# A change to a kernel

A Trainium2 kernel in raw Bass. Each change is traced through the code before it is run; then its result is given, and at the end why.

## The inputs

From the reference program:

~~~python
D_MODEL = 1024
BATCH = 1
SEQ = 256
DEPTH = 1
N_META = 16
D_MIX = 2 * D_MODEL
EPS = 1e-6
HG_WIDTH = D_MIX // 2
HG_DK = 128
HG_HEADS = HG_WIDTH // 128
HG_DV = HG_WIDTH // HG_HEADS
HG_KEY = HG_HEADS * HG_DK
HG_CHUNK = 16
M2_WIDTH = D_MIX - HG_WIDTH
M2_HEADDIM = 64
M2_HEADS = M2_WIDTH // M2_HEADDIM
M2_STATE = 128
M2_GROUPS = 2
M2_HPG = M2_HEADS // M2_GROUPS
M2_GN = M2_GROUPS * M2_STATE
M2_XBC = M2_WIDTH + 2 * M2_GN
M2_CONV = 4
M2_CHUNK = 64
DT_MIN = 1e-3
DT_MAX = 1e-1
D_FF = 2816
FFN_CONV = 3
PROJ_SIZES = (HG_KEY, HG_KEY, HG_WIDTH, HG_WIDTH, M2_WIDTH, M2_XBC, M2_HEADS)
D_PROJ = sum(PROJ_SIZES)
PROJ_SPLITS = tuple(int(v) for v in np.cumsum(PROJ_SIZES)[:-1])
GRID_W = 64
CTX_LEN = 256
CONV_WIDTH = D_MODEL // 2
RET_HEADS = 4
RET_HEAD_DIM = (D_MODEL - CONV_WIDTH) // RET_HEADS
RET_WIDTH = RET_HEADS * RET_HEAD_DIM
MIX_WIDTH = CONV_WIDTH + RET_WIDTH
RET_CHUNK = 128
ROPE_BASE = 10000.0
N_EXPERTS = 16
EC_CAPACITY_FACTOR = 2
RMS_EPS = 1e-6
def setup_inputs(seed=0):
    out = dict(first_inputs(seed))
    for name, value in second_inputs(seed + 1).items():
        if name != "x":
            out[name + "_2"] = value
    return out
def setup_inputs(seed=0):
    import zlib
    import numpy as np
    out = dict(_drawn_inputs(seed))
    spreads = {}
    factors = {'hg_lb_logits': 4.429,
     'post_ffn_g_2': 4.024,
     'conv_b_2': 3.062,
     'ret_norm_g_2': 3.85,
     'b_router_2': 4.817}
    for name, (base, spread) in spreads.items():
        noise = np.random.default_rng([zlib.crc32(name.encode()), seed]).standard_normal(out[name].shape)
        drawn = base * np.exp(spread * noise) if base else spread * noise
        out[name] = jnp.asarray(drawn.astype(out[name].dtype))
    for name, factor in factors.items():
        out[name] = (out[name] * factor).astype(out[name].dtype)
    return out
~~~

## The kernel

This version passes the check below. Parts that the changes do not touch are left out, as marked.

~~~python
from contextlib import ExitStack
import numpy as np
import concourse.bass as bass
from concourse import mybir
F32 = mybir.dt.float32
F32R = mybir.dt.float32r
U32 = mybir.dt.uint32
ACT = mybir.ActivationFunctionType
ALU = mybir.AluOpType
AX = mybir.AxisListType.X
P = 128
D = 1024
KT = D // P
META, SEQ = 16, 256
T = META + SEQ
# ... lines 16 to 19 left out
HEADS = 8
# ... lines 21 to 32 left out
TQ, TF_, TI, TG, TZ, TX, TBM, TCM = 0, 8, 16, 24, 32, 40, 48, 50
NPROJ = 52
def par_rows():
    plan = [
        [("norm1", 8), ("lb0", 8), ("lb1", 8), ("hgn", 8), ("m2cw", 48), ("m2cb", 12), ("m2n", 8),
# ... lines 38 to 90 left out
        self.engine, self.sem, self.n, self.turn = engine, sem, 0, 0
# ... lines 92 to 96 left out
    def link(self, ins):
        self(ins)
        self.wait()
# ... lines 100 to 106 left out
def build(nc, a, out):
    with ExitStack() as ctx:
# ... lines 109 to 111 left out
        def ev(name):
            if name not in sems:
                sems[name] = ctx.enter_context(nc.semaphore("s_" + name))
            return sems[name]
# ... lines 116 to 133 left out
        ones1 = sb("ones1", [P, P])
        eps = sb("eps", [P, 2])
        bc = sb("bc", [P, 2, 2 * L])
        small = sb("small", [P, 256])
        wsm = sb("wsm", [P, 2, KT, 16])
        tkq = sb("tkq", [P, 3, 3, 16])
        bcast8 = sb("bcast8", [P, 40])
        ps = ctx.enter_context(nc.psum_tensor("ps", [P, 8, 512], F32))
        def xT(k):
            return hT[:, k, META:T]
        class Arena:
            def __init__(self, at):
                self.at = at
            def take(self, *shape):
                n = int(np.prod(shape))
                v = arena[:, self.at:self.at + n]
                self.at += n
                assert self.at <= WORDS, self.at
                if len(shape) == 2:
                    v = v.rearrange("p (a b) -> p a b", a=shape[0])
                if len(shape) == 3:
                    v = v.rearrange("p (a b c) -> p a b c", a=shape[0], b=shape[1])
                return v
        def cs(name, rows=P):
            at, n = CST[name]
            return cst[0:rows, at:at + n]
        ident = cs("ident")
        def pc(name, i=0, n=1):
            b, at, rows = PAR[name]
            return par[:, b * P + at + i:b * P + at + i + n]
        A = Arena(0)
        proj = A.take(NPROJ, T)
        mrow = A.take(512)
        mrow2 = Arena(RH * L + RH * 2 * L).take(512)
        x_at = A.at
        tok = A.take(3, D)
        prow = A.take(4, P)
        chan = A.take(2, T)[0:16]
        A = Arena(x_at)
        hg_B = A.take(2, 4, T)
        hg_D = A.take(2, 4, 256)
        hg_K0 = A.take(2, T)
        hg_v = A.take(3, P)
        hg_ke = A.take(2, P)
# ... lines 178 to 185 stand in the diff
        m2_x = A.take(3, 512)
        m2_b = A.take(2, P)
        m2_cb = A.take(2, P)
        m2_cb2 = A.take(16)
        m2_seg = A.take(256)
        m2P2 = A.take(4, 16)[0:16]
        m2C = A.take(4, 144)
        assert A.at <= x_at + 3 * D + 4 * P
        A = Arena(WORDS - T - 16)
        m2_halves = A.take(1, T)[0:48, 0]
        m2_pick = A.take(1, 16)[0:48, 0]
        A = Arena((TG + 4) * T)
        m2_xe = A.take(2, 512)
        m2_S = A.take(2, 512)
        m2P0 = A.take(4, P)
        m2P1 = A.take(4, P)
        assert A.at <= TX * T
        def ch(row):
            return chan[:, row, :] if row < 2 else arena[0:16, rows_at + (row - 2) * T:rows_at + (row - 1) * T]
        A = Arena(0)
        act_ = A.take(FT, L)
        fc = A.take(2, 2, L)
        A.at = FT * T + 4 * T
        dist_at = A.at
        dist = A.take(12, L)
        ctok = A.take(2, D)
        vtok = ctok.rearrange("p w (a b) -> p (w a) b", b=512).rearrange("p h (t c) -> p h t c", t=4)
        hx_at = A.at
        hx = A.take(KT, 2 * L)
        act_hi = Arena(A.at).take(FT, L)
        uhi2 = Arena(dist_at).take(KT, KEPT)
        hxhi = A.take(KT, 2 * L)
        pu = hx[:, 4:8, L:2 * L]
        rD = A.take(2, 4, L)
        A = Arena(0)
        pq = A.take(4, L)
        pk = A.take(4, 2 * L)
        pv = A.take(4, 2 * L)
        pcg = A.take(4, L)
        pb = pk[:, :, 0:L]
        pg = Arena(RH * L + RH * 2 * L).take(4, L)
        mx = Arena(RH * L).take(KT, L)
        rr = cst[:, CST["mask"][0]:CST["mask"][0] + 4 * L].rearrange("p (a b) -> p a b", a=2)
        rP_ = uT[:].rearrange("p a b -> p (a b)")[:, 0:8 * L].rearrange("p (a b c) -> p a b c", a=2, b=4)
        ry = pq
        A = Arena(0)
# ... lines 232 to 245 left out
        A = Arena(rtk_at)
# ... lines 247 to 347 left out
        def _(sp):
# ... lines 349 to 417 left out
            for i in range(12):
# ... lines 419 to 422 left out
                elif i < FIRST:
# ... lines 424 to 439 left out
        def _(pe):
# ... lines 441 to 495 left out
            def ada(n):
# ... lines 497 to 500 left out
                elif part == 0:
                    pe.wait_ge(ev("mod_done"), third)
# ... lines 503 to 523 left out
            def m2_turn(g):
# ... lines 525 to 527 left out
                    pe.wait_ge(ev("m2_out"), 4)
                for w, (t0, n) in enumerate(WINDOWS):
                    for c in range(4):
                        pe.transpose(ps[0:n, 4 + w, c * P:c * P + P], proj[:, TX + 4 * g + c, t0:t0 + n], ident)
                for w in range(2):
                    mm = pe.transpose(ps[:, 7, w * P:w * P + P], proj[:, TBM + g, w * P:w * P + P], ident)
                mm.then_inc(ev("m2_turned"), 1)
            def m2_states(g):
                pe.wait_ge(ev("m2_staged"), g + 1)
                for w in range(2):
                    s = slice(w * P, w * P + P)
                    pe.matmul(ps[:, 4, w * P:w * P + P], proj[:, TBM + g, s], proj[:, TCM + g, s], start=True, stop=True)
                pe.matmul(ps[0:16, 5, 0:16], proj[:, TBM + g, 256:T], proj[:, TCM + g, 256:T], start=True, stop=True)
                for w in range(2):
                    mm = pe.matmul(ps[:, 6 + w, :], m2_b[:, w, :], m2_xe[:, w, :], start=True, stop=True)
                mm.then_inc(ev("m2_update"), 1)
            def m2_spread(q):
                pe.wait_ge(ev("m2_group"), q // 2 + 1)
                pe.wait_ge(ev("m2_tk"), 1)
                if q % 2:
                    pe.wait_ge(ev("m2_out"), 2 * q)
                for w, (t0, n) in enumerate(WINDOWS):
                    for j in range(4):
                        hd = 4 * q + j
                        mm = pe.matmul(ps[:, (4, 5, 7)[w], j * n:j * n + n], r_(m2_pick[:, hd:hd + 1]).to_broadcast([48, P]),
                                       r_(m2_halves[:, t0:t0 + n]), start=True, stop=True)
                mm.then_inc(ev("m2_a"), 1)
            def m2_heads(q):
                pe.wait_ge(ev("m2_pc"), q + 1)
                if q:
                    pe.wait_ge(ev("m2_out"), 2 * q)
                for pair in range(2):
                    def each(product):
                        for hh in range(2):
                            j = 2 * pair + hh
                            mm = product(ps[64 * hh:64 * hh + 64, 6 + pair, :], j, slice((4 * (q % 2) + j) * M2P, (4 * (q % 2) + j + 1) * M2P))
                        return mm
                    each(lambda o, j, c: pe.matmul(o[:, 0:128], m2_x[:, 0, c], m2P0[:, j, :], start=True, stop=True))
                    each(lambda o, j, c: pe.matmul(o[:, 128:256], m2_x[:, 1, c], m2P1[:, j, :], start=True, stop=False))
                    each(lambda o, j, c: pe.matmul(o[:, 128:256], m2_S[:, 0, c], m2C[:, j, 0:128], start=False, stop=True))
                    each(lambda o, j, c: pe.matmul(o[:, 256:T], m2_x[0:16, 2, c], m2P2[:, j, :], start=True, stop=False))
                    mm = each(lambda o, j, c: pe.matmul(o[:, 256:T], m2_S[:, 1, c], m2C[:, j, 128:144], start=False, stop=True))
                    mm.then_inc(ev("m2_y"), 1)
            def hg_turn(h):
# ... lines 572 to 578 stand in the diff
                    pe.transpose(ps[0:n, 6, w * P:w * P + P], proj[:, TI + h, t0:t0 + n], ident)
                for w in range(2):
                    mm = pe.transpose(ps[:, 7, w * P:w * P + P], hg_D[:, b, 3, w * P:w * P + P], ident)
                mm.then_inc(ev("hg_turned"), 1)
                keys = [hg_K0[:, b], hg_D[:, b, 0, :], hg_D[:, b, 1, :], hg_D[:, b, 2, :]]
                for l in range(4):
                    q = hg_B[:, b, max(l - 1, 0), :]
                    for w in range(2):
                        s = slice(w * P, w * P + P)
# ... lines 588 to 594 stand in the diff
                mm.then_inc(ev("hg_update"), 1)
            def hg_out(h):
                b = h % 2
                pe.wait_ge(ev("hg_masked"), h + 1)
                pe.matmul(ps[:, 6, 0:128], hg_v[:, 0, :], hg_P[:, 0, :], start=True, stop=True)
                group([(hg_v[:, 1, :], hg_P[:, 1, :]), (hg_S[:, 0, :], hg_B[:, b, 3, 128:256])], ps[:, 6, 128:256])
                pe.matmul(ps[:, 6, 256:T], hg_v[0:16, 2, :], hg_P2[0:16, :], start=True, stop=False)
# ... lines 602 to 616 stand in the diff
                    pe.wait_ge(ev("small_loaded"), 16 * 8)
                    o = open_tile("dt")
                    done(group([(wsm[:, 0, k, :], uT[:, k, :]) for k in range(KT)], o[0:16, 0:T]))
                if j == 3:
                    pe.wait_ge(ev("par2_loaded"), 16 * sum(PAR_LOADS[1:]))
                    turn_parameters([1, 2, 3])
                if j == 16:
                    m2_turn_rows()
                if j in (17, 24):
                    m2_turn((17, 24).index(j))
                if j in (18, 25):
                    m2_states((18, 25).index(j))
                if j in (21, 23, 28, 30):
                    m2_heads((21, 23, 28, 30).index(j))
                if j in (19, 21, 26, 28):
                    m2_spread((19, 21, 26, 28).index(j))
                hgrn(j)
                if j == 50:
                    norm_sum("mz0", T, lambda k: proj[:, TX + k, :], ones4, 4)
                if j in (18, 33):
                    turn_mod((18, 33).index(j))
                o = open_tile(f"p{j}")
                if m == 0:
# ... lines 640 to 647 stand in the diff
                done(mm)
                if m == 3:
                    used()
                    if n < 8:
                        ada(n)
            def out_products(k, o, blocks, first=False, last=False):
                cb, m = divmod(k, 4)
                for n, b in enumerate(blocks):
                    half, i = divmod(b, KT)
                    if half:
                        pe.wait_ge(ev("m2_normed"), 1 + i // 4)
                    else:
                        pe.wait_ge(ev("hg_head"), i + 1)
                    weights(u_out[cb][half])
                    x = proj[:, (TZ if half else TQ) + i, KEPT0:T]
                    mm = pe.matmul(o[:, 0:KEPT], kcols(u_out[cb][half], m)[:, i, :], x,
                                   start=first and n == 0, stop=last and n == len(blocks) - 1)
                return mm
            def out_used():
                pe.nop().then_inc(ev("units_used"), 2)
            early = [open_tile(f"o{k}") for k in range(3)]
            def three(blocks, first=False, last=False):
                for k in range(3):
                    mm = out_products(k, early[k], blocks, first, last)
                return mm
            hgrn(52)
            three(range(0, 4), first=True)
# ... lines 675 to 687 stand in the diff
            out_products(3, ps[:, 3, :], [0, 1, 2, 3, 4, 5] + list(range(8, 16)), first=True)
            three([6])
            out_products(3, ps[:, 3, :], [6])
            for k in range(3):
                done(out_products(k, early[k], [7], last=True))
            out_products(3, ps[:, 3, :], [7], last=True).then_inc(ev("o3_done"), 1)
            pe.wait_ge(ev("o3_done"), 1)
            out_used()
            for k in range(4, KT):
                o = open_tile(f"o{k}")
                done(out_products(k, o, range(16), True, True))
            pe.wait_ge(ev("tiles_done"), opened[0])
            out_used()
            def last_sums(name, width, acc, last):
                o = open_tile(name)
                pe.matmul(o[:, 0:width], ones[:], acc, start=True, stop=False)
                squares[0] += 1
                pe.wait_ge(ev("squares"), squares[0])
                done(pe.matmul(o[:, 0:width], ones[:], last, start=False, stop=True))
            squares[0] += KT - 1
            pe.wait_ge(ev("norm2_sums"), 1)
            last_sums("n2", KEPT, uT[:, 0, 0:KEPT], uT[:, KT - 1, 0:KEPT])
            pe.wait_ge(ev("tiles_freed"), opened[0] - 1)
            pe.nop().then_inc(ev("out_done"), 1)
            pe.wait_ge(ev("stream_tiles"), KT + 4)
            for n in (8, 9):
                ada(n)
            def side_by_side(names, width, xhi, xlo, ready):
                tiles = [open_tile(name) for name in names]
                for k in range(KT):
                    pe.wait_ge(ev(ready), k + 1)
                    for name, o in zip(names, tiles):
                        mm = split_products(name, o[:, 0:width], xhi, xlo, first=k == 0, last=k == KT - 1, ks=[k])
                        if k == KT - 1:
                            done(mm)
            side_by_side(["f0", "f1", "f2"], KEPT, lambda k: uhi2[:, k, :], lambda k: uT[:, k, 0:KEPT], "u_tiles")
            for i in range(FT):
                for s in range(2):
                    if 2 * i + s >= 3:
                        o = open_tile(f"f{2 * i + s}")
                        done(split_products(f"f{2 * i + s}", o[:, 0:KEPT], lambda k: uhi2[:, k, :], lambda k: uT[:, k, 0:KEPT]))
                if i % 2 == 1:
                    used(2 if i == 1 else 1)
# ... lines 731 to 744 left out
            for k, i in DOWN:
# ... lines 746 to 756 left out
                elif k % 4 == 3:
# ... lines 758 to 805 left out
            def ret_mean(h, which):
# ... lines 807 to 810 left out
                pe.matmul(ps[:, 3, 0:L], ones1[:], src, start=True, stop=True).then_inc(ev("ret_mean"), 1)
# ... lines 812 to 932 left out
        def _(act):
# ... lines 934 to 950 left out
            def root(name, n, at=0, small_term=0):
                act.wait_ge(ev("tiles_done"), TN[name] + 1)
                act.activation(bc[:, 0, at:at + n], bank_of(name)[:, 0:n], ACT.Sqrt, bias=eps[:, small_term:small_term + 1]).then_inc(ev("tiles_freed"), 1)
# ... lines 954 to 966 left out
            rows("hgn", r1(a["hg_norm_w"]))
# ... lines 968 to 972 left out
            rows("cctx", a["c_ctx_2"].rearrange("(k p) -> k p", p=P))
            for k in range(KT):
                act.wait_ge(ev("stream_tiles"), k + 1)
                act.activation(uT[:, k, :], hT[:, k, :], ACT.Square).then_inc(ev("squares"), 1)
            act.wait_ge(ev("par_ready"), 1)
            act.wait_ge(ev("cond_cleared"), 1)
            st(act.activation(cond[:, :, 0], pc("c", 0, 8), ACT.Silu))
            st.link(act.activation(cond[:, :, 1], pc("cctx", 0, 8), ACT.Silu))
            act.nop().then_inc(ev("cond_ready"), 1)
            act.wait_ge(ev("lb_shift"), 1)
            act.activation(small[:, 0:16], small[:, 0:16], ACT.Exp).then_inc(ev("lb_exp"), 1)
            root("n1", T)
            def conv_silu(t):
                act.wait_ge(ev("m2_conv_sum"), t + 1)
                act.activation(proj[:, TX + t, :], m2_t[:, t % 2, :], ACT.Silu).then_inc(ev("m2_conv"), 1)
            def dt_first():
                act.wait_ge(ev("small_loaded"), 16 * 8)
                evict("dt", ch(1), T, ACT.Identity, rows=16, bias=chan[:, 0, 0:1])
                st.link(act.activation(chan[:, 0, 2:3], chan[:, 0, 1:2], ACT.Exp))
                act.wait_ge(ev("tiles_freed"), TN["dt"] + 1)
                act.nop().then_inc(ev("dt_in"), 1)
                act.wait_ge(ev("dt_abs"), 1)
                act.activation(ch(6), ch(5), ACT.Exp, scale=-1.0).then_inc(ev("dt_exp"), 1)
                act.wait_ge(ev("dt_one"), 1)
                act.activation(ch(8), ch(7), ACT.Ln).then_inc(ev("dt_log"), 1)
            def dt_end():
                act.wait_ge(ev("m2_end"), 1)
                act.activation(ch(3)[:, 0:256], ch(4)[:, 0:256], ACT.Exp).then_inc(ev("m2_end_exp"), 1)
            def m2_exp(q):
                act.wait_ge(ev("m2_a"), q + 1)
                if q:
                    act.wait_ge(ev("m2_y"), 2 * q)
                act.activation(m2C[:, :, 0:128], ps[:, 5, :].rearrange("p (h t) -> p h t", h=4), ACT.Exp).then_inc(ev("m2_ea"), 1)
                act.activation(m2C[:, :, 128:144], ps[:, 7, 0:64].rearrange("p (h t) -> p h t", h=4), ACT.Exp).then_inc(ev("m2_ea"), 1)
                for w, buf in enumerate((m2P0, m2P1, m2P2)):
                    act.wait_ge(ev("m2_seg"), 3 * q + w + 1)
                    act.activation(buf, buf, ACT.Exp).then_inc(ev("m2_seg_exp"), 1)
            def hg_log(h):
                act.wait_ge(ev("hg_f"), h + 1)
                act.activation(hg_lf, hg_f, ACT.Ln).then_inc(ev("hg_log"), 1)
            def hg_exps(h):
                b = h % 2
                act.wait_ge(ev("hg_b"), h + 1)
# ... lines 1016 to 1021 stand in the diff
            def hgrn(j):
                h = (j - 32) // 3
                if j < 32 or h >= HEADS:
# ... lines 1025 to 1040 stand in the diff
                    act.activation(proj[:, TX + 4 * g + k, :], proj[:, TZ + 4 * g + k, :], ACT.Square).then_inc(ev("squares"), 1)
            for j in range(NPROJ):
                n, m = divmod(j, 4)
                if 2 <= j <= 13:
                    conv_silu(j - 2)
                if j == 12:
                    dt_first()
                if j == 14:
                    dt_end()
                if j in (19, 21, 26, 28):
                    m2_exp((19, 21, 26, 28).index(j))
                if j == 30:
                    hg_log(0)
                    hg_exps(0)
                hgrn(j)
                if j == 49:
                    gate_squares(0)
                if j == 50:
                    root("mz0", T)
                unit_ = ORDER[n]
                fn = {0: ACT.Silu, 1: ACT.Sigmoid, 2: ACT.Copy, 3: ACT.Silu, 4: ACT.Silu}.get(unit_ // 2, ACT.Copy)
                evict(f"p{j}", proj[:, 4 * unit_ + m, :], T, fn)
                act.wait_ge(ev("tiles_freed"), TN[f"p{j}"] + 1)
                act.nop().then_inc(ev("proj_tiles"), 1)
            hgrn(52)
            gate_squares(1)
            hgrn(53)
            act.wait_ge(ev("mz1_done"), 1)
            act.activation(bc[:, 0, 0:T], ps[:, 3, 0:T], ACT.Sqrt, bias=eps[:, 0:1]).then_inc(ev("root"), 1)
            hgrn(54)
            hgrn(55)
            for k in range(KT):
                if k >= 5:
                    round_weights(f"f{k - 5}")
                act.wait_ge(ev("stream_tiles"), KT + k + 1)
                act.activation(uT[:, k, 0:KEPT], hT[:, k, KEPT0:T], ACT.Square).then_inc(ev("squares"), 1)
            root("n2", KEPT)
            act.wait_ge(ev("out_done"), 1)
            round_stream(uhi2, 1, KEPT)
            def act_round(i):
                act.wait_ge(ev("act_full"), i + 1)
                act.activation(r_(act_hi[:, i, :]), act_[:, i, :], ACT.Copy).then_inc(ev("act_hi"), 1)
            for i in range(FT):
                for s in range(2):
# ... lines 1085 to 1089 left out
                    act.activation(fc[:, i % 2, s, :], bank_of(f"f{2 * i + s}")[:, 2:KEPT], ACT.Identity, scale=pc("ffw2", m),
                                   bias=pc("ffb", m)).then_inc(ev("ffn_tap"), 1)
# ... lines 1092 to 1095 left out
                if i == 17:
                    act.wait_ge(ev("ctx_copied"), 4)
                    act.activation(hx[:, :, 0:L], hx[:, :, L:2 * L], ACT.Square).then_inc(ev("ctx_squared"), 1)
                if i == 18:
                    act.wait_ge(ev("ctx_mean"), 1)
                    act.activation(bc[:, 0, L:2 * L], ps[:, 6, 0:L], ACT.Sqrt, bias=eps[:, 0:1]).then_inc(ev("ctx_root"), 1)
                    act.wait_ge(ev("fin_squared"), 1)
                    st.link(act.activation(small[:, 216:224], small[:, 216:224], ACT.Sqrt, bias=eps[:, 0:1]))
            round_weights("d2.0")
            act_round(FT - 1)
            def stream_squares(k):
                act.wait_ge(ev("stream_tiles"), 2 * KT + k + 1)
                act.activation(hx[:, k, 0:L], xT(k), ACT.Square, scale=small[:, 216 + k:217 + k]).then_inc(ev("squares"), 1)
                act.activation(uT[:, k, 0:L], xT(k), ACT.Square).then_inc(ev("squares"), 1)
            for n, (k, i) in enumerate(DOWN):
                round_weights(f"d{k}.{i}")
                if n == 4:
                    act.wait_ge(ev("lg_abs"), 1)
                    act.activation(small[:, 40:48], small[:, 32:40], ACT.Exp, scale=-1.0).then_inc(ev("lg_exp"), 1)
                if n == 6:
                    act.wait_ge(ev("lg_one"), 1)
                    act.activation(small[:, 56:64], small[:, 48:56], ACT.Ln).then_inc(ev("lg_log"), 1)
# ... lines 1118 to 1123 left out
            for k in range(KT):
                act.wait_ge(ev("mod_scaled"), k + 1)
                act.activation(r_(hxhi[:, k, 0:L]), hx[:, k, 0:L], ACT.Identity, bias=mod[:, k, 0:1]).then_inc(ev("u_hi"), 1)
            act.activation(r_(hxhi[:, :, L:2 * L]), hx[:, :, L:2 * L], ACT.Copy).then_inc(ev("u_hi"), 1)
            def ret_powers(h):
                act.wait_ge(ev("ret_arg"), h + 1)
                st(act.activation(rD[:, h % 2, 0:2, :], rD[:, h % 2, 0:2, :], ACT.Exp))
                st(act.activation(rD[:, h % 2, 2:4, :], dist[:, 4:6, :], ACT.Exp, scale=small[:, 80 + h:81 + h]))
                st.link(act.activation(rr[:, 0, :], dist[:, 6:8, :].rearrange("p a b -> p (a b)"), ACT.Exp, scale=small[:, 84 + h:85 + h]))
                act.nop().then_inc(ev("ret_pow"), 1)
            def ret_square(h):
                act.wait_ge(ev("ret_centred"), h + 1)
                act.activation(rr[:, 1, 0:L], ry[:, h, :], ACT.Square).then_inc(ev("ret_sq"), 1)
            def ret_root(h):
# ... lines 1138 to 1140 left out
                act.activation(bc[:, 0, 0:L], ps[:, 3, 0:L], ACT.Sqrt, bias=eps[:, 0:1]).then_inc(ev("ret_mean_read"), 1)
# ... lines 1142 to 1163 left out
            for k in range(KT):
                act.wait_ge(ev("mx_tiles"), k + 1)
                act.activation(uT[:, k, 0:L], mx[:, k, :], ACT.Square).then_inc(ev("squares"), 1)
            root("n5", L)
            for k in range(KT):
                act.wait_ge(ev("x_tiles"), KT + k + 1)
                act.activation(uT[:, k, 0:L], xT(k), ACT.Square).then_inc(ev("squares"), 1)
            root("n6", L)
            for k in range(KT):
                act.wait_ge(ev("mod_scaled"), KT + k + 1)
                act.activation(h2[:, k, :], h2[:, k, :], ACT.Identity, bias=mod[:, 24 + k, 0:1]).then_inc(ev("mod_tiles"), 1)
            act.wait_ge(ev("router_steps"), 1)
            act.activation(aff[:], aff[:], ACT.Exp).then_inc(ev("soft_exp"), 1)
# ... lines 1177 to 1190 left out
            for w in range(2):
# ... lines 1192 to 1194 left out
                act.activation(ysq.rearrange("p (a b) -> p a b", a=2), ps[:, 4 + 2 * w:6 + 2 * w, :], ACT.Square,
                               accum_out=small[:, 200 + w:201 + w]).then_inc(ev("y_squared"), 1)
                act.wait_ge(ev("y_squared"), w + 1)
                act.activation(small[:, 202 + w:203 + w], small[:, 200 + w:201 + w], ACT.Sqrt, scale=1.0 / D, bias=eps[:, 0:1]).then_inc(ev("y_root"), 1)
# ... lines 1199 to 1204 left out
        def _(dve):
            st = Steps(dve, ev("dve_steps"))
            tt, ts, stt = dve.tensor_tensor, dve.tensor_scalar, dve.scalar_tensor_tensor
            roots = [0]
            def inverse_root(n):
                roots[0] += 1
                dve.wait_ge(ev("root"), roots[0])
                st.link(dve.reciprocal(bc[:, 1, 0:n], bc[:, 0, 0:n]))
            st(dve.memset(ones[:], 1.0 / D))
            st(dve.memset(ones4[:], 1.0 / 512))
            st(dve.memset(ones1[:], 1.0 / P))
            st(dve.memset(eps[:, 0:1], 1e-6))
            st(dve.memset(eps[:, 1:2], 1e-12))
# ... lines 1218 to 1227 left out
            st.link(tt(small[:, 16:24], pc("lb0", 0, 8), pc("lb1", 0, 8), ALU.max))
            st(tt(small[:, 0:8], pc("lb0", 0, 8), small[:, 16:24], ALU.subtract))
            st.link(tt(small[:, 8:16], pc("lb1", 0, 8), small[:, 16:24], ALU.subtract))
# ... lines 1231 to 1233 left out
            st.link(dve.reciprocal(small[:, 24:32], small[:, 16:24]))
# ... lines 1235 to 1237 left out
            def scaled(name, k, t0):
                n = T - t0
                stt(uT[:, k, 0:n], hT[:, k, t0:T], pc(name, k), bc[:, 1, 0:n], ALU.mult, ALU.mult).then_inc(ev("u_full"), 1)
# ... lines 1241 to 1249 left out
            def mod_add(third):
                dve.wait_ge(ev("mod_turned"), third + 1)
                tt(mod[:, 16 * third:16 * third + 16, :].rearrange("p (j b) c -> p b j c", b=4),
                   ps[:, 3, 0:32].rearrange("p (b j c) -> p b j c", b=4, j=4),
                   pc("bada", 16 * third, 16).rearrange("p (j b) -> p b j", b=4).unsqueeze(3).to_broadcast([P, 4, 4, 2]),
                   ALU.add).then_inc(ev("mod_done"), 1)
            def conv(t):
                dve.wait_ge(ev("proj_tiles"), t + 1)
                x, o = proj[:, TX + t, :], m2_t[:, t % 2, :]
# ... lines 1259 to 1262 left out
                st.link(ts(o, x, pc("m2cw", 36 + t), pc("m2cb", t), ALU.mult, ALU.add))
                for s in (1, 2, 3):
                    ins = stt(o[:, s:T], x[:, 0:T - s], pc("m2cw", 12 * (3 - s) + t), o[:, s:T], ALU.mult, ALU.add)
# ... lines 1266 to 1268 left out
            def log1p_of_exp(u, e, one, lg, tmp, ev_abs, ev_exp, ev_one, ev_log):
                st.link(stt(tmp, u, -1.0, u, ALU.mult, ALU.max))
# ... lines 1271 to 1277 left out
                st.link(dve.reciprocal(tmp, tmp))
# ... lines 1279 to 1282 left out
            def dt_rows():
                dve.wait_ge(ev("dt_in"), 1)
                log1p_of_exp(ch(1), ch(6), ch(7), ch(8), ch(5), "dt_abs", "dt_exp", "dt_one", "dt_log")
                st.link(stt(ch(1), ch(1), 0.0, ch(8), ALU.max, ALU.add))
# ... lines 1287 to 1330 left out
            def m2_scores(q):
# ... lines 1332 to 1348 left out
                st(tt(m2C, m2C, proj[:, TCM + g, 128:T].unsqueeze(1).to_broadcast([P, 4, 144]), ALU.mult))
# ... lines 1350 to 1355 left out
            def m2_outputs(q):
                for pair in range(2):
                    c = 2 * q + pair
                    dve.wait_ge(ev("m2_y"), c + 1)
                    stt(proj[:, TX + c, :], proj[:, TX + c, :], bcast8[:, c:c + 1], ps[:, 6 + pair, 0:T], ALU.mult, ALU.add).then_inc(ev("m2_out"), 1)
            def m2_gate(g):
                dve.wait_ge(ev("m2_out"), 8)
                dve.wait_ge(ev("proj_tiles"), 48 + 4 * g)
                z = proj[:, TZ + 4 * g:TZ + 4 * g + 4, :]
                tt(z, z, proj[:, TX + 4 * g:TX + 4 * g + 4, :], ALU.mult).then_inc(ev("m2_gated"), 1)
            def m2_norm(g):
                inverse_root(T)
                dve.wait_ge(ev("m2_gated"), g + 1)
                for k in range(4):
                    m = TZ + 4 * g + k
                    st(stt(proj[:, m, :], proj[:, m, :], pc("m2n", 4 * g + k), bc[:, 1, 0:T], ALU.mult, ALU.mult))
                st.wait()
                dve.nop().then_inc(ev("m2_normed"), 1)
            reset = cs("reset").rearrange("p (l t) -> p l t", l=4)
            mask = cs("mask").bitcast(U32).rearrange("p (l r) -> p l r", l=4)
            def hg_cumulate(h):
                b = h % 2
                dve.wait_ge(ev("proj_tiles"), 16 if h < 4 else 32)
                st.link(ts(hg_f, proj[:, h + TF_, :], oml[:, h:h + 1], lb[:, h:h + 1], ALU.mult, ALU.add))
                dve.nop().then_inc(ev("hg_f"), 1)
                st(ts(hg_k, hg_f, -1.0, 1.0, ALU.mult, ALU.add))
                dve.wait_ge(ev("hg_log"), h + 1)
                for l in range(4):
                    st(dve.tensor_tensor_scan(hg_B[:, b, l, :], reset[:, l, :], hg_lf, 0.0, ALU.mult, ALU.add))
                st.wait()
                for l, w in enumerate(LEVELS):
                    B = hg_B[:, b, l, 0:256].rearrange("p (c w) -> p c w", w=w)
                    st(tt(hg_D[:, b, l, :].rearrange("p (c w) -> p c w", w=w),
                          B[:, :, w - 1:w].to_broadcast([P, 256 // w, w]), B, ALU.subtract))
                st.wait()
                dve.nop().then_inc(ev("hg_b"), 1)
            def hg_decay(h):
                b = h % 2
                dve.wait_ge(ev("hg_exp"), h + 1)
                st(dve.tensor_copy(small[:, 120 + b:121 + b], hg_B[:, b, 3, 255:256]))
                st(tt(hg_K0[:, b], hg_K0[:, b], hg_k, ALU.mult))
                st(tt(hg_D[:, b], hg_D[:, b], hg_k[:, 0:256].unsqueeze(1).to_broadcast([P, 4, 256]), ALU.mult))
                st.wait()
                dve.wait_ge(ev("proj_tiles"), 24 if h < 4 else 40)
                st.link(tt(hg_B[:, b], hg_B[:, b], proj[:, h + TQ, :].unsqueeze(1).to_broadcast([P, 4, T]), ALU.mult))
                dve.nop().then_inc(ev("hg_staged"), 1)
            def hg_values(h):
                dve.wait_ge(ev("hg_turned"), h + 1)
                st(dve.tensor_copy(hg_v[:, 0:2, :], ps[:, 6, 0:256].rearrange("p (w c) -> p w c", w=2)))
                st(dve.tensor_copy(hg_v[0:16, 2, :], ps[0:16, 6, 256:384]))
                st.wait()
                dve.nop().then_inc(ev("hg_v"), 1)
            def hg_mask(h):
                dve.wait_ge(ev("hg_scores"), h + 1)
                for l in range(4):
                    st.link(dve.copy_predicated(hg_P, mask[:, l, :].unsqueeze(1).to_broadcast([P, 2, P]),
                                                ps[:, 4 + l // 2, (l % 2) * 256:(l % 2) * 256 + 256].rearrange("p (w r) -> p w r", w=2)))
                st.link(dve.copy_predicated(hg_P2[0:16, :], mask[0:16, 0, 0:16], ps[0:16, 6, 384:400]))
            def hg_states(h):
                dve.wait_ge(ev("hg_update"), h + 1)
# ... lines 1416 to 1428 stand in the diff
                    return
# ... lines 1430 to 1442 stand in the diff
                if 1 <= j <= 12:
                    conv(j - 1)
                if j in (16, 32):
                    mod_row((16, 32).index(j))
                if j in (19, 34):
                    mod_add((19, 34).index(j))
                if j == 4:
                    dve.wait_ge(ev("par_turned"), 2)
                    for b in (1, 2, 3):
                        st(dve.tensor_copy(par[:, b * P:b * P + PAR_ROWS[b]], ps[:, 4, b * P:b * P + PAR_ROWS[b]]))
                    st.wait()
                if j == 12:
                    dt_rows()
                if j == 16:
                    m2_tokens()
                if j in (17, 24):
                    m2_stage((17, 24).index(j))
                if j in (18, 25):
                    m2_masks((18, 25).index(j))
                if j in (21, 23, 28, 30):
                    m2_outputs((21, 23, 28, 30).index(j))
                if j in (19, 21, 26, 28):
                    m2_scores((19, 21, 26, 28).index(j))
                if j == 30:
                    dve.wait_ge(ev("m2_out"), 8)
                    st(dve.memset(hg_P, 0.0))
                    st.link(dve.memset(hg_P2, 0.0))
                    hg_cumulate(0)
                    hg_decay(0)
                hgrn(j)
                if j == 48:
                    m2_gate(0)
            m2_gate(1)
            hgrn(52)
            m2_norm(0)
            hgrn(53)
            hgrn(54)
            m2_norm(1)
            hgrn(55)
            def add_tile(name, k, t0):
                if name == "o3":
                    dve.wait_ge(ev("o3_done"), 1)
                    st.link(tt(hT[:, k, t0:T], hT[:, k, t0:T], ps[:, 3, 0:T - t0], ALU.add))
                    dve.nop().then_inc(ev("stream_tiles"), 1)
# ... lines 1487 to 1512 left out
            for i in range(FT):
                for s in range(2):
# ... lines 1515 to 1517 left out
                    st.link(stt(o, x[:, 1:L + 1], pc("ffw01", 44 + m), o, ALU.mult, ALU.add))
                    st.link(stt(o, x[:, 0:L], pc("ffw01", m), o, ALU.mult, ALU.add))
# ... lines 1520 to 1529 left out
                if i == 13:
                    tt(small[:, 216:224], pc("fin", 0, 8), pc("fin", 0, 8), ALU.mult).then_inc(ev("fin_squared"), 1)
                if i == 18:
                    for c in range(2):
                        st(stt(gain[:, :, c], mod[:, 8:16, c], 1.0, pc("prem", 0, 8), ALU.add, ALU.mult))
                    st.wait()
                    st(tt(small[:, 208:216], gain[:, :, 0], pc("fin", 0, 8), ALU.mult))
            act_rest(FT - 1)
            def ret_args(h):
# ... lines 1539 to 1541 left out
                st.link(stt(rD[:, h % 2, 0:2, :], dist[:, 2:4, :], small[:, 84 + h:85 + h], rD[:, h % 2, 0:2, :], ALU.mult, ALU.add))
# ... lines 1543 to 1545 left out
            st.link(stt(small[:, 80:88], lgt, 0.0, small[:, 56:64], ALU.min, ALU.subtract))
            def context_rows():
                dve.wait_ge(ev("ctx_root"), 1)
                st.link(dve.reciprocal(bc[:, 1, L:2 * L], bc[:, 0, L:2 * L]))
                for k in range(KT):
                    st(stt(hx[:, k, L:2 * L], hx[:, k, L:2 * L], gain[:, k, 1:2], bc[:, 1, L:2 * L], ALU.mult, ALU.mult))
# ... lines 1552 to 1565 left out
            for k in range(KT + 1):
                if k < KT:
                    stt(hx[:, k, 0:L], xT(k), small[:, 208 + k:209 + k], bc[:, 1, 0:L], ALU.mult, ALU.mult).then_inc(ev("mod_scaled"), 1)
                if k:
                    dve.wait_ge(ev("u_hi"), KT + k)
                    x = hx[:, k - 1, 0:L]
                    stt(r_(x), x, mod[:, k - 1, 0:1], f_(hxhi[:, k - 1, 0:L]), ALU.add, ALU.subtract).then_inc(ev("mod_tiles"), 1)
# ... lines 1573 to 1578 left out
            st.link(dve.reciprocal(bc[:, 1, L:2 * L], bc[:, 0, L:2 * L]))
            for k in range(KT):
                stt(xT(k), xT(k), pc("fin", k), bc[:, 1, L:2 * L], ALU.mult, ALU.mult).then_inc(ev("x_tiles"), 1)
            mod_add(2)
            dve.wait_ge(ev("mod_done"), 3)
# ... lines 1584 to 1598 left out
            def ret_decayed(h):
# ... lines 1600 to 1605 left out
                for i in range(2):
                    st(stt(rP_[:, h % 2][:, 2 * i:2 * i + 2, :], ps[:, 4 + i, :].rearrange("p (a b) -> p a b", a=2), float(P) ** -0.5,
# ... lines 1608 to 1619 left out
            def ret_norm(h):
                dve.wait_ge(ev("ret_root"), h + 1)
                st.link(dve.reciprocal(bc[:, 1, 0:L], bc[:, 0, 0:L]))
                dve.nop().then_inc(ev("ret_normed"), 1)
                st.link(stt(ry[:, h, :], ry[:, h, :], pc("retn", h), bc[:, 1, 0:L], ALU.mult, ALU.mult))
# ... lines 1625 to 1627 left out
            def conv_rows(k):
                dve.wait_ge(ev("cgx_copied"), 5 + k)
                st.link(tt(pu[:, k, :], pu[:, k, :], pcg[:, k, :], ALU.mult))
                st.link(ts(pcg[:, k, :], pu[:, k, :], pc("cw2", 4 + k), pc("cb2", k), ALU.mult, ALU.add))
                o = pcg[:, k, :].rearrange("p (r c) -> p r c", c=64)
                x = pu[:, k, :].rearrange("p (r c) -> p r c", c=64)
                st.link(stt(o[:, :, 1:64], x[:, :, 0:63], pc("cw2", k), o[:, :, 1:64], ALU.mult, ALU.add))
                st.link(stt(o[:, :, 0:63], x[:, :, 1:64], pc("cw2", 8 + k), o[:, :, 0:63], ALU.mult, ALU.add))
# ... lines 1636 to 1671 left out
            def onto_stream():
                for k in range(KT):
                    st.link(stt(mx[:, k, :], mx[:, k, :], small[:, 128 + k:129 + k], bc[:, 1, 0:L], ALU.mult, ALU.mult))
                    tt(xT(k), xT(k), mx[:, k, :], ALU.add).then_inc(ev("x_tiles"), 1)
            st(tt(small[:, 128:136], mod[:, 16:24, 0], pc("postm", 0, 8), ALU.mult))
            st.link(tt(small[:, 152:160], mod[:, 40:48, 0], pc("postf", 0, 8), ALU.mult))
            dve.nop().then_inc(ev("gain7"), 1)
            st(stt(small[:, 144:152], mod[:, 32:40, 0], 1.0, pc("pref", 0, 8), ALU.add, ALU.mult))
# ... lines 1680 to 1683 left out
            for k in range(KT):
                stt(h2[:, k, :], xT(k), small[:, 144 + k:145 + k], bc[:, 1, 0:L], ALU.mult, ALU.mult).then_inc(ev("mod_scaled"), 1)
# ... lines 1686 to 1692 left out
            st.link(dve.reciprocal(small[:, 164:166], small[:, 162:164]))
# ... lines 1694 to 1739 left out
            for w in range(2):
                dve.wait_ge(ev("y_root"), w + 1)
                st.link(dve.reciprocal(small[:, 204 + w:205 + w], small[:, 202 + w:203 + w]))
                y = ps[:, 4 + 2 * w:6 + 2 * w, :]
                t = ytmp[:, w, :].rearrange("p (a b) -> p a b", a=2)
                st.link(stt(t, y, small[:, 204 + w:205 + w], gtok.rearrange("p (a b) -> p a b", a=2), ALU.mult, ALU.mult))
# ... lines 1746 to 1763 left out
~~~

## The check

Each version is built for the chip and then run in the instruction-level simulator with its race detector on. The run must end, and the outputs must be finite and agree with the reference within bounds. A version can fail by a data race, a semaphore race, a deadlock, NaN or inf, wrong values, a read of memory that it has not written, or a refusal by the build. The simulator fills memory that was never written with NaN and refuses most reads of bytes that still belong to an earlier tile. The race detector takes semaphore waits and drains, with what follows from them, as order. Queue order serves between TensorE's matmuls and transposes, except in the row-tile case below; on another engine it does not order a compute instruction's write after an earlier compute instruction's read, whatever the distance. It also counts as data races, when nothing orders them, two engines on one PSUM bank and 32-partition quadrant, reads included; two matmuls from different row tiles of one tiling mode into one bank and quadrant; and two Pool instructions in which different Q7 cores both read or both write the same 16 partitions, the cores being counted from each operand's start partition. A wait on an engine's compute instruction covers its earlier compute instructions. Most reads of SBUF or PSUM bytes last written under another tensor's name are refused, padding included.

## Change 1, to the kernel above

~~~diff
--- before.py
+++ after.py
@@ -178,8 +178,8 @@
         hg_P = A.take(2, P)
         hg_P2 = A.take(16)
         hg_S = A.take(2, P)
+        hg_inv = A.take(1, T)[:, 0]
         hg_f, hg_k, hg_lf, hg_sq = (proj[:, TBM + i, :] for i in range(4))
-        hg_o = hg_sq
         A = Arena(x_at)
         m2_t = A.take(2, T)
         rows_at = A.at
@@ -572,7 +572,7 @@
                 b = h % 2
                 pe.wait_ge(ev("hg_staged"), h + 1)
                 if h:
-                    pe.wait_ge(ev("hg_head"), h)
+                    pe.wait_ge(ev("hg_gated"), h)
                 else:
                     pe.wait_ge(ev("m2_out"), 8)
                 for w, (t0, n) in enumerate(WINDOWS):
@@ -588,7 +588,6 @@
                         pe.matmul(ps[:, 4 + l // 2, (l % 2) * 256 + w * P:(l % 2) * 256 + w * P + P], keys[l][:, s], q[:, s], start=True, stop=True)
                 pe.wait_ge(ev("hg_v"), h + 1)
                 pe.matmul(ps[0:16, 6, 384:400], hg_K0[:, b, 256:T], hg_B[:, b, 0, 256:T], start=True, stop=True).then_inc(ev("hg_scores"), 1)
-            def hg_updates(h):
                 pe.wait_ge(ev("hg_ke"), h + 1)
                 for w in range(2):
                     mm = pe.matmul(ps[:, 7, w * P:w * P + P], hg_ke[:, w, :], hg_v[:, w, :], start=True, stop=True)
@@ -602,15 +601,15 @@
                 pe.matmul(ps[:, 6, 256:T], hg_S[:, 1, :], hg_B[:, b, 3, 256:T], start=False, stop=True).then_inc(ev("hg_out"), 1)
             def hg_mean(h):
                 pe.wait_ge(ev("hg_squared"), h + 1)
-                pe.matmul(ps[:, 7, 0:T], ones1[:], hg_sq, start=True, stop=True).then_inc(ev("hg_mean"), 1)
+                if h == 0:
+                    pe.wait_ge(ev("mod_done"), 2)
+                elif h < HEADS - 1:
+                    pe.wait_ge(ev("hg_log_mean"), h)
+                pe.matmul(ps[:, 7 if h == HEADS - 1 else 3, 0:T], ones1[:], hg_sq, start=True, stop=True).then_inc(ev("hg_mean"), 1)
             def hgrn(j):
                 h = (j - 32) // 3
                 if j >= 32 and h < HEADS:
-                    (hg_turn, hg_updates, hg_mean)[(j - 32) % 3](h)
-            def hgrn_inside(j):
-                h = (j - 32) // 3
-                if j >= 32 and h < HEADS and (j - 32) % 3 == 1:
-                    hg_out(h)
+                    (hg_turn, hg_out, hg_mean)[(j - 32) % 3](h)
             for j in range(NPROJ):
                 n, m = divmod(j, 4)
                 if j == 12:
@@ -640,8 +639,6 @@
                     weights(u_in[n])
                 w = kcols(u_in[n], m)
                 for k in range(KT):
-                    if k == 4:
-                        hgrn_inside(j)
                     if j == 0:
                         pe.wait_ge(ev("u_full"), k + 1)
                     mm = pe.matmul(o[:, 0:T], w[:, k, :], uT[:, k, :], start=k == 0, stop=k == KT - 1)
@@ -675,13 +672,13 @@
             hgrn(53)
             three(range(4, 6))
             hgrn(54)
+            pe.wait_ge(ev("hg_log_mean"), HEADS - 1)
             for k in range(4):
                 squares[0] += 1
                 pe.wait_ge(ev("squares"), squares[0])
                 mm = pe.matmul(ps[:, 3, 0:T], ones4[:], proj[:, TX + 4 + k, :], start=k == 0, stop=k == 3)
             mm.then_inc(ev("mz1_done"), 1)
             three(range(8, 12))
-            hgrn_inside(54)
             three(range(12, 14))
             hgrn(55)
             three(range(14, 16))
@@ -1016,6 +1013,14 @@
                 st(act.activation(hg_K0[:, b], hg_B[:, b, 0, :], ACT.Exp, scale=-1.0))
                 st.link(act.activation(hg_D[:, b], hg_D[:, b], ACT.Exp))
                 act.activation(hg_B[:, b], hg_B[:, b], ACT.Exp).then_inc(ev("hg_exp"), 1)
+            def hg_log_mean(h):
+                act.wait_ge(ev("hg_mean"), h + 1)
+                if h:
+                    act.wait_ge(ev("hg_head"), h)
+                act.activation(hg_inv, ps[:, 7 if h == HEADS - 1 else 3, 0:T], ACT.Ln, bias=eps[:, 0:1]).then_inc(ev("hg_log_mean"), 1)
+            def hg_inverse(h):
+                act.wait_ge(ev("hg_log_mean"), h + 1)
+                act.activation(hg_inv, hg_inv, ACT.Exp, scale=-0.5).then_inc(ev("hg_inverse"), 1)
             def hg_keys(h):
                 act.wait_ge(ev("hg_turned"), h + 1)
                 act.activation(hg_ke, ps[:, 7, 0:256].rearrange("p (w c) -> p w c", w=2), ACT.Copy).then_inc(ev("hg_ke"), 1)
@@ -1025,16 +1030,21 @@
                     return
                 if (j - 32) % 3 == 0:
                     hg_keys(h)
+                    if h:
+                        hg_log_mean(h - 1)
                     if h + 1 < HEADS:
                         hg_log(h + 1)
+                    if h:
+                        hg_inverse(h - 1)
+                    act.wait_ge(ev("hg_out"), h + 1)
+                    if h:
+                        act.wait_ge(ev("hg_mean"), h)
+                    act.activation(hg_sq, ps[:, 6, 0:T], ACT.Square).then_inc(ev("hg_squared"), 1)
                     if h + 1 < HEADS:
                         hg_exps(h + 1)
-                if (j - 32) % 3 == 1:
-                    act.wait_ge(ev("hg_out"), h + 1)
-                    act.activation(hg_sq, ps[:, 6, 0:T], ACT.Square).then_inc(ev("hg_squared"), 1)
-                if (j - 32) % 3 == 2:
-                    act.wait_ge(ev("hg_mean"), h + 1)
-                    act.activation(hg_lf, ps[:, 7, 0:T], ACT.Sqrt, bias=eps[:, 0:1]).then_inc(ev("hg_root"), 1)
+                if (j - 32) % 3 == 2 and h == HEADS - 1:
+                    hg_log_mean(h)
+                    hg_inverse(h)
             def gate_squares(g):
                 act.wait_ge(ev("m2_gated"), g + 1)
                 for k in range(4):
@@ -1416,13 +1426,14 @@
                 st.link(dve.tensor_copy(hg_S[:, 0, :], ps[:, 7, 0:128]))
                 st.link(stt(hg_S[:, 1, :], hg_S[:, 0, :], small[:, 120 + h % 2:121 + h % 2], ps[:, 7, 128:256], ALU.mult, ALU.add))
                 dve.nop().then_inc(ev("hg_masked"), 1)
+            def hg_gate(h):
+                dve.wait_ge(ev("hg_squared"), h + 1)
+                dve.wait_ge(ev("proj_tiles"), 28 if h < 4 else 44)
+                stt(proj[:, h + TQ, :], ps[:, 6, 0:T], pc("hgn", h), proj[:, h + TG, :], ALU.mult, ALU.mult).then_inc(ev("hg_gated"), 1)
             def hg_finish(h):
-                dve.wait_ge(ev("hg_root"), h + 1)
-                dve.wait_ge(ev("proj_tiles"), 28 if h < 4 else 44)
-                st.link(dve.reciprocal(hg_f, hg_lf))
-                st.link(stt(hg_o, ps[:, 6, 0:T], pc("hgn", h), hg_f, ALU.mult, ALU.mult))
-                tt(proj[:, h + TQ, :], hg_o, proj[:, h + TG, :], ALU.mult).then_inc(ev("hg_head"), 1)
-                dve.wait_ge(ev("hg_head"), h + 1)
+                dve.wait_ge(ev("hg_inverse"), h + 1)
+                dve.wait_ge(ev("hg_gated"), h + 1)
+                tt(proj[:, h + TQ, :], proj[:, h + TQ, :], hg_inv, ALU.mult).then_inc(ev("hg_head"), 1)
             def hgrn(j):
                 h = (j - 32) // 3
                 if j < 32 or h >= HEADS:
@@ -1430,13 +1441,16 @@
                 if (j - 32) % 3 == 0:
                     hg_values(h)
                     hg_mask(h)
+                    hg_states(h)
                     if h + 1 < HEADS:
                         hg_cumulate(h + 1)
                 if (j - 32) % 3 == 1:
-                    hg_states(h)
+                    hg_gate(h)
+                    if h:
+                        hg_finish(h - 1)
                     if h + 1 < HEADS:
                         hg_decay(h + 1)
-                if (j - 32) % 3 == 2:
+                if (j - 32) % 3 == 2 and h == HEADS - 1:
                     hg_finish(h)
             for j in range(NPROJ):
                 n, m = divmod(j, 4)
~~~

### Trace

1. The hunks, in order.
 - Allocation: `hg_inv = A.take(1, T)[:, 0]` after `hg_S`; `hg_o` removed.
 - PE `hg_turn`: the wait for h > 0 moves from `hg_head` h to `hg_gated` h. It guards banks 4 to 7.
 - `hg_updates` is folded into `hg_turn` (bank 7, `hg_ke`, `hg_update`).
 - `hg_mean` writes bank 3 for h = 0..6 and bank 7 for h = 7, with waits on `mod_done` 2 or `hg_log_mean` h. `hg_out` becomes its own step at phase 1.
 - The mid-tile call of `hgrn_inside` at k == 4 is removed.
 - Tail: `hg_log_mean` 7 is awaited before mz1 in bank 3; the `hgrn_inside(54)` call is removed.
 - Act: new `hg_log_mean` (Ln) and `hg_inverse` (Exp, scale -0.5) on `hg_inv`; Square moves to phase 0; the Sqrt and `hg_root` go.
 - DVE: `hg_gate` is new; `hg_finish` is one multiply, a head late; `hg_states` moves to phase 0.

2. Space and aliasing of `hg_inv`. proj takes 52*272 = 14144 words and mrow 512, so x_at = 14656. Before `hg_inv` stand 2176 + 2048 + 544 + 384 + 256 + 256 + 16 + 256 = 5936 words, so it covers 20592..20864. The passing layout reaches hx 12192..16288, hxhi at 16288 + 4096 = 20384, or act_hi at 21920, and rD after hxhi at 22432, so WORDS is at least 22432. `m2_halves` then starts at or above 22144. chan ends at x_at + 4128, and the m2 buffers end by x_at + 3584. The only later printed tenant of those words is `act_hi`, in the FFN, after the last `hg_head`. `A.take(1, T)[:, 0]` has shape [P, T]. No overlap is visible.

3. Do banks 4 to 7 stay safe when `hg_turn(h)` waits only for `hg_gated` h? `hg_gate(h-1)` first waits `hg_squared`, so both bank 6 readers are finished. `hg_states(h-1)` and `hg_mask(h-1)` are linked on DVE and precede it, so banks 4, 5 and 7 are free. `hg_finish` no longer reads PSUM. For h = 0 `m2_out` 8 stands as before.

4. Bank 7 inside `hg_turn`: the update matmuls come after `pe.wait_ge(ev("hg_ke"), h + 1)`, which covers the Act read; their `hg_v` operand is covered by the `hg_v` wait above. Meanwhile DVE's `hg_mask` reads banks 4, 5 and 6 after `hg_scores`, and PE writes only 7 there. `hg_states` waits `hg_update`.

5. Bank 3. At j = 33 PE does `hg_out(0)` and then `turn_mod(1)`; DVE at j = 34 reads bank 3 in `mod_add(1)` and raises `mod_done` to 2. `hg_mean(0)` at j = 34 awaits 2, so the read is over. Can another increment meet that? `mod_add(0)` gives 1, `mod_add(1)` gives 2, and `mod_add(2)` is far later. The printed adaLN calls in the loop end with n = 7 at j = 31; n = 8 follows `out_done`. `hg_mean(1)` at j = 37 awaits `hg_log_mean` 1, the read of mean 0, issued by Act at j = 35. `hg_mean(6)` at call 52 awaits 6. mz1 then awaits 7, so mean 6 has been read. The first bank 3 write for o3 follows `three(range(12, 14))`, which awaits `m2_normed` 2 and thereby the Act mz1 Sqrt. Mean 7 goes to bank 7, whose DVE readers are behind `hg_masked` 8.

6. Deadlock at the first head. Act at j = 32: `hg_keys(0)`, `hg_log(1)`, then `hg_out` 1, before evicting p32. PE must therefore finish p32 and reach `hg_out(0)` at j = 33, before opening p33. Act has freed through p31, and the ring holds at least three tiles (o0..o2 are open together), so p32 opens. `hg_out(0)` needs `hg_masked` 1, which DVE gives at j = 32 from `hg_turned`, `hg_scores` and `hg_update`; the last needs `hg_ke`, issued earlier on Act. `hg_log(1)` needs `hg_f` 2 from `hg_cumulate(1)`, after `hg_states(0)`. No cycle.

7. A middle head, h = 4, j = 44. Act: keys(4), log_mean(3) needs `hg_mean` 4 (PE, j = 43) and `hg_head` 3 (DVE finish(2), j = 42). Then `hg_log(5)`, inverse(3), Square(4), exps(5). DVE at j = 45: `hg_gate(4)` awaits `proj_tiles` 44; p43 was evicted before Act entered j = 44. finish(3) awaits `hg_inverse` 4, which Act issues before the Square. decay(5) awaits `hg_exp` 6 from the same Act turn. All progress.

8. j = 50, h = 6: Act awaits `hg_out` 7 before `root("mz0")`. PE opens mz0 and p50, then reaches `hg_out(6)` at j = 51. In a ring of three, mz0 needs p47 freed and p50 needs p48; Act has freed p49. `gate_squares(0)` at j = 49 supplies the squares. This closes without a cycle.

9. The tail. PE: mean(6), `three(0..3)` needs `hg_head` 4, turn(7), `three(4, 5)` needs 6, given by finish(5) at j = 51. Then out(7), `hg_log_mean` 7, mz1. Act: `gate_squares(1)`, keys(7), log_mean(6), inverse(6), Square(7) after `hg_out` 8, then `mz1_done`. DVE: `m2_norm(0)`, head 7 states, gate(7), finish(6), `m2_norm(1)`, finish(7). The Act rewrite of `bc[:, 0]` for mz1 follows `hg_masked` 8, which DVE raises after `m2_norm(0)`, so that reciprocal is done. log_mean(7) needs `hg_head` 7 from finish(6). `out_products` for blocks 6 and 7 awaits `hg_head` 7 and 8, both delivered.

10. SBUF hazards. `hg_inv`: Ln for h awaits `hg_head` h, after the DVE read of head h-1, and transitively after the Exp of h-1. Exp awaits Ln's completion by `hg_log_mean`, and DVE awaits `hg_inverse`. `hg_sq`: Square(h) awaits `hg_mean` h, the PE read of h-1; its first write, now at j = 32, follows `hg_out` 1, behind `m2_out` 8, so the old C row is unused. `proj[:, h + TQ, :]`: gate overwrites it after decay(h), whose read is linked, and finish awaits `hg_gated` h + 1.

11. Reordered buffers. `hg_cumulate(h+1)` rewrites `hg_B[:, b]` of head h-1 after DVE awaited `hg_scores` h+1, which covers PE's `hg_out(h-1)`. `hg_v`, `hg_ke` and `hg_S` are rewritten after a later PE event. `hg_states(h)` reads `small[:, 120 + h % 2]` before decay(h+1) writes the other column. `hg_lf` and `hg_f` lose their second role, leaving only the cumulate and log pair.

12. Legality and values. The gate multiply has one PSUM input, one SBUF input and a pointer scalar. exp(-0.5*ln(mean + 1e-6)) equals the old reciprocal root, and the multiplications commute. The Trainium skill's page "ScalarE: Activation LUTs" puts measured exp error at 165 ULP, small in fp32. Ln's argument is positive.

13. Hidden lines (ring helper, SP loads, `turn_mod`) cannot be checked. The riskiest new access is the mean in bank 3, closed by `pe.wait_ge(ev("mod_done"), 2)`, the `hg_log_mean` waits and the wait for `HEADS - 1` before mz1. No failure follows from the printed lines, so the forecast is that the version should pass.

Verdict before the run: it passes the check (chance of passing: 87 in 100).

### Result

The version passed the check. It also gave the right result on a Trainium2 chip.

## Why change 1 passed

A near version failed with a data race:

~~~text
PsumBankConflict: PSUM bank conflict (core 0): Activation READ(ps) and the earlier DVE READ(ps) both use PSUM bank 6, partitions 0-31, and nothing orders them: the earlier instruction is DVE instruction #219 and engine Activation is only synchronized with DVE instructions through #218.
[cut]
~~~

From that version to this one:

~~~diff
--- before.py
+++ after.py
@@ -574,5 +574,4 @@
                 if h:
                     pe.wait_ge(ev("hg_gated"), h)
-                    pe.wait_ge(ev("hg_squared"), h)
                 else:
                     pe.wait_ge(ev("m2_out"), 8)
@@ -1038,9 +1037,10 @@
                     if h:
                         hg_inverse(h - 1)
+                    act.wait_ge(ev("hg_out"), h + 1)
+                    if h:
+                        act.wait_ge(ev("hg_mean"), h)
+                    act.activation(hg_sq, ps[:, 6, 0:T], ACT.Square).then_inc(ev("hg_squared"), 1)
                     if h + 1 < HEADS:
                         hg_exps(h + 1)
-                if (j - 32) % 3 == 1:
-                    act.wait_ge(ev("hg_out"), h + 1)
-                    act.activation(hg_sq, ps[:, 6, 0:T], ACT.Square).then_inc(ev("hg_squared"), 1)
                 if (j - 32) % 3 == 2 and h == HEADS - 1:
                     hg_log_mean(h)
@@ -1428,5 +1428,5 @@
                 dve.nop().then_inc(ev("hg_masked"), 1)
             def hg_gate(h):
-                dve.wait_ge(ev("hg_out"), h + 1)
+                dve.wait_ge(ev("hg_squared"), h + 1)
                 dve.wait_ge(ev("proj_tiles"), 28 if h < 4 else 44)
                 stt(proj[:, h + TQ, :], ps[:, 6, 0:T], pc("hgn", h), proj[:, h + TG, :], ALU.mult, ALU.mult).then_inc(ev("hg_gated"), 1)
~~~

The easiest place to break is PSUM bank 6 after `hg_out(h)`. Two engines read `ps[:, 6, 0:T]`: Act for the `Square` into `hg_sq`, and DVE in `hg_gate`. In the near version both waited for `hg_out` and neither waited for the other's read (the gate's other wait, on `proj_tiles`, does not cover the `Square`), so nothing ordered the two reads. Its message names exactly such a pair, an Activation read and an earlier DVE read of bank 6. The DVE instruction #219 is likely the `stt` of `hg_gate`, since the message does not quote it.

The passing version opens the gate with `dve.wait_ge(ev("hg_squared"), h + 1)`, so the DVE read starts after the Act read has completed. In the other direction, `pe.wait_ge(ev("hg_gated"), h)` comes before the next head's bank 6 writes, and the next `Square` waits for `hg_out`, which follows them. Because the gate now implies `hg_squared`, dropping the PE wait on `hg_squared` loses nothing.

The rule is that two engines on one bank and quadrant need an order, reads included. It stands in the message and on the Trainium skill's PSUM page, where Act and DVE reads collided on trn2.

The moved `Square` causes no cycle: `hg_keys(h)` is issued before it, so PE and DVE can reach `hg_out(h)`, and so is `hg_log(h + 1)`, so DVE can finish `hg_cumulate(h + 1)` and reach the gate.

The trace in hindsight. Step 3 decided it: "`hg_gate(h-1)` first waits `hg_squared`, so both bank 6 readers are finished". It used the fact to protect the next PE write and did not state that the two reads would themselves collide; step 13 named bank 3 as riskiest.

Step 2 is false in "The only later printed tenant of those words is `act_hi`". With the trace's own sizes `rD` covers 20384..22432, which also contains 20592..20864. It is written in the retention part, after the last `hg_head`, so the overlap is harmless.

The result settles the deadlock doubts of steps 6 to 9 for the simulator. Steps 6 and 8 rested on a tile ring whose helper is left out, and step 2 on an unprinted `L` and `FT`.

To carry over. When a fused or split step leaves two engines reading one PSUM bank after the same matmul, check that one reader waits for the other's completion, and that the next write to the bank waits for the last reader.
